# A change to a kernel

A Trainium2 kernel in Tile. Each change is traced through the code before it is run; then its result is given, and at the end why.

## The reference

~~~python
import numpy as np
def setup_inputs():
    B, S, N, D = (16, 4096, 2048, 512)
    return {'x': np.random.randn(B, S, D).astype(np.float32), 'indices': np.sort(np.stack([np.random.choice(S, N, replace=False) for _ in range(B)]), axis=1).astype(np.int64), 'w': np.random.randn(D, D).astype(np.float32)}
def reference(x, indices, w):
    B, S, D = x.shape
    N = indices.shape[1]
    b_idx = np.arange(B)[:, None]
    gathered = x[b_idx, indices, :].copy()
    cs = np.cumsum(gathered, axis=1)
    return np.matmul(cs, w).astype(np.float32)
import numpy as _np_drawn
_drawn = setup_inputs
def setup_inputs():
    _np_drawn.random.seed(137565180)
    return _drawn()
~~~

## The kernel

This version passes the check below.

~~~python
from contextlib import ExitStack
import concourse.bass as bass
import concourse.tile as tile
from concourse import bass_utils, mybir
from concourse._compat import with_exitstack
P = 128
FP32 = mybir.dt.float32
FP16 = mybir.dt.float16
U32 = mybir.dt.uint32
class Lane:
    def __init__(self, eng):
        self.eng = eng
        self.seen = {}
    def need(self, sem, value):
        if value > 0 and self.seen.get(sem.num, 0) < value:
            self.eng.wait_ge(sem, value)
            self.seen[sem.num] = value
@with_exitstack
def kernel_body(
    ctx: ExitStack,
    tc: tile.TileContext,
    x: bass.AP,
    indices: bass.AP,
    w: bass.AP,
    out: bass.AP,
):
    nc = tc.nc
    B, S, D = x.shape
    N = indices.shape[1]
    R = 2
    Q = P // R
    DC = D // P
    NT = N // P
    T = B * NT
    G = T // R
    GB = NT // R
    KI = T // P
    FIRST = 2 * R
    NG = 16
    NH = 4
    NA = 4
    NB = 2
    NC = 4
    NO = 8
    LOOP = 4
    AH = 2
    assert D == 512 and N % (R * P) == 0 and T % P == 0
    x_flat = x.rearrange("b s d -> (b s) d")
    const = ctx.enter_context(tc.tile_pool(name="const", bufs=1))
    ps = ctx.enter_context(tc.tile_pool(name="ps", bufs=1, space=bass.MemoryType.PSUM))
    idx_first = const.tile([P, FIRST, 2], U32)
    idx64 = const.tile([P, KI, 2 * P], U32)
    idxf = const.tile([P, KI, P], FP32)
    idxg = const.tile([P, KI, P], U32)
    w32 = const.tile([P, DC, D], FP32)
    w16 = const.tile([P, DC, D], FP16)
    ut = const.tile([P, R, Q], FP16)
    ident = const.tile([P, P], FP32)
    zeros = const.tile([P, D], FP16)
    spare = const.tile([P, 1], FP16)
    g32 = [const.tile([P, R, D], FP32, name=f"g32_{i}") for i in range(NG // R)]
    g16 = [const.tile([P, R, D], FP16, name=f"g16_{i}") for i in range(NH)]
    cst = [const.tile([P, DC, R, P], FP16, name=f"cst{i}") for i in range(NC)]
    ob = [const.tile([P, R, D], FP32, name=f"ob{i}") for i in range(NO)]
    pa = [ps.tile([P, DC, R, Q], FP32, name=f"pa{i}") for i in range(NA)]
    pb = [ps.tile([P, R, D], FP32, name=f"pb{i}") for i in range(NB)]
    ctx.enter_context(tc.tile_critical(no_gpsimd_drain=True))
    def sem(name):
        return tc.alloc_semaphore(name)
    s_z, s_ut, s_wc, s_if, s_pt, s_prep, s_c0, s_c1 = (
        sem(f"s_{n}") for n in ("z", "ut", "wc", "if", "pt", "prep", "c0", "c1")
    )
    s_first = [sem(f"s_first{k}") for k in range(2)]
    s_w = [sem(f"s_w{c}") for c in range(DC)]
    s_idx = [sem(f"s_idx{k}") for k in range(KI)]
    s_el = [sem(f"s_el{j}") for j in range(R)]
    s_ol = [sem(f"s_ol{j}") for j in range(R)]
    s_g = [sem(f"s_g{i}") for i in range(NG)]
    s_o = [sem(f"s_o{i}") for i in range(NO)]
    s_c = sem("s_c")
    s_a = sem("s_a")
    s_d = sem("s_d")
    s_b = sem("s_b")
    s_e = sem("s_e")
    pool, pe, dve, act, sp = (
        Lane(e) for e in (nc.gpsimd, nc.tensor, nc.vector, nc.scalar, nc.sync)
    )
    def gather(t):
        g, r = divmod(t, R)
        if g >= NG // R:
            pool.need(s_c0, R)
            pool.need(s_c, g - NG // R)
        if t < FIRST:
            pool.need(s_first[g], 16)
            ap = idx_first[:, t, 0:1]
        else:
            pool.need(s_prep, t // P + 1)
            ap = idxg[:, t // P, t % P : t % P + 1]
        nc.gpsimd.indirect_dma_start(
            out=g32[g % (NG // R)][:, r, :],
            out_offset=None,
            in_=x_flat,
            in_offset=bass.IndirectOffsetOnAxis(ap=ap, axis=0),
            element_offset=(t // NT) * S * D,
        ).then_inc(s_g[t % NG], 16)
    def cast(g):
        for t in range(R * g, R * g + R):
            act.need(s_g[t % NG], 16 * (t // NG + 1))
        act.need(s_a, R * (g - NH + 1))
        nc.scalar.copy(out=g16[g % NH][:], in_=g32[g % (NG // R)][:]).then_inc(s_c, 1)
    def cast_tile(t, done):
        g, r = divmod(t, R)
        act.need(s_g[t % NG], 16 * (t // NG + 1))
        act.need(s_a, R * (g - NH + 1))
        nc.scalar.copy(out=g16[g % NH][:, r], in_=g32[g % (NG // R)][:, r]).then_inc(done, 1)
    def sums(t, first=0):
        g, r = divmod(t, R)
        if isinstance(first, int):
            if g in (0, G - 1):
                pe.need(s_c1 if g else s_c0, r + 1)
            else:
                pe.need(s_c, g)
            pe.need(s_ut, 4)
            pe.need(s_d, t - NA + 1)
        elif r == 0:
            nc.tensor.wait_ge(s_c, first + g)
        for c in range(DC):
            mm = nc.tensor.matmul(
                out=pa[t % NA][:, c],
                lhsT=g16[g % NH][:, r, c * P : (c + 1) * P],
                rhs=ut[:],
                start=(c == 0),
                stop=(c == DC - 1),
            )
        mm.then_inc(s_a, 1)
    def carry(t):
        g, r = divmod(t, R)
        dve.need(s_b, R * (g - NC + 1))
        dve.need(s_a, t + 1)
        dst = cst[g % NC][:, :, :, r * Q : (r + 1) * Q]
        if t % NT == 0:
            nc.vector.tensor_copy(out=dst, in_=pa[t % NA][:]).then_inc(s_d, 1)
            return
        e = (r - 1) % R
        last = cst[(t - 1) // R % NC][:, :, R - 1, e * Q + Q - 1 : e * Q + Q]
        dve.need(s_d, t)
        nc.vector.tensor_tensor(
            out=dst,
            in0=pa[t % NA][:],
            in1=last.unsqueeze(2).broadcast_to([P, DC, R, Q]),
            op=mybir.AluOpType.add,
        ).then_inc(s_d, 1)
    def project(g, j, first=0):
        if isinstance(first, int):
            pe.need(s_wc, DC)
            pe.need(s_d, R * (g + 1))
            pe.need(s_e, g - NB + 1)
        elif j == 0:
            nc.tensor.wait_ge(s_d, R * first + R * (g + 1))
            nc.tensor.wait_ge(s_e, first + (g - NB + 1))
        for c in range(DC):
            mm = nc.tensor.matmul(
                out=pb[g % NB][:, j],
                lhsT=cst[g % NC][:, c, j, :],
                rhs=w16[:, c, :],
                start=(c == 0),
                stop=(c == DC - 1),
            )
        mm.then_inc(s_b, 1)
    def drain(g):
        act.need(s_o[g % NO], 16 * (g // NO))
        act.need(s_b, R * (g + 1))
        nc.scalar.copy(out=ob[g % NO][:], in_=pb[g % NB][:]).then_inc(s_e, 1)
    def store(g):
        b, h = divmod(g, GB)
        dst = out[b, h * R * P : (h + 1) * R * P, :].rearrange("(p j) d -> p j d", j=R)
        sp.need(s_e, g + 1)
        nc.sync.dma_start(out=dst, in_=ob[g % NO][:]).then_inc(s_o[g % NO], 16)
    def drain_last(j, lane, copy):
        g = G - 1
        lane.need(s_o[g % NO], 16 * (g // NO))
        lane.need(s_b, R * g + j + 1)
        copy(out=ob[g % NO][:, j], in_=pb[g % NB][:, j]).then_inc(s_el[j], 1)
    def store_last():
        b, h = divmod(G - 1, GB)
        dst = out[b, h * R * P : (h + 1) * R * P, :].rearrange("(p j) d -> p j d", j=R)
        for j in range(R):
            sp.need(s_el[j], 1)
            nc.sync.dma_start(out=dst[:, j], in_=ob[(G - 1) % NO][:, j]).then_inc(s_ol[j], 16)
    with nc.allow_non_contiguous_dma(reason="a few indices, one per partition"):
        for k, eng in enumerate((nc.sync, nc.scalar)):
            t = k * R
            eng.dma_start(
                out=idx_first[:, t : t + R, :],
                in_=indices[0, t * P : (t + R) * P]
                .bitcast(U32)
                .rearrange("(t p w) -> p t w", p=P, w=2),
            ).then_inc(s_first[k], 16)
    idx_rows = indices.bitcast(U32).rearrange("b (t q) -> (b t) q", q=2 * P)
    for k in range(KI):
        nc.sync.dma_start(
            out=idx64[:, k, :], in_=idx_rows[k * P : (k + 1) * P, :]
        ).then_inc(s_idx[k], 16)
    for c in range(DC):
        nc.sync.dma_start(out=w32[:, c, :], in_=w[c * P : (c + 1) * P, :]).then_inc(s_w[c], 16)
    for g in range(G - 1):
        store(g)
    store_last()
    for g in range(G - NO, G - 1):
        sp.need(s_o[g % NO], 16 * (g // NO + 1))
    for j in range(R):
        sp.need(s_ol[j], 16)
    nc.gpsimd.memset(ident[:], 1.0).then_inc(s_ut, 1)
    nc.gpsimd.memset(ut[:], 1.0).then_inc(s_ut, 1)
    pool.need(s_ut, 2)
    nc.gpsimd.affine_select(
        out=ident[:],
        in_=ident[:],
        compare_op=mybir.AluOpType.is_equal,
        fill=0.0,
        base=0,
        pattern=[[-1, P]],
        channel_multiplier=1,
    ).then_inc(s_ut, 1)
    nc.gpsimd.affine_select(
        out=ut[:],
        in_=ut[:],
        compare_op=mybir.AluOpType.is_ge,
        fill=0.0,
        base=0,
        pattern=[[1, R], [R, Q]],
        channel_multiplier=-1,
    ).then_inc(s_ut, 1)
    for t in range(T):
        gather(t)
    nc.gpsimd.drain()
    def busy(n):
        pe.need(s_z, 1)
        for _ in range(n):
            nc.tensor.matmul(
                out=pb[NB - 1][:, R - 1], lhsT=zeros[:, :P], rhs=zeros[:], start=True, stop=True
            )
    nc.vector.memset(zeros[:], 0.0).then_inc(s_z, 1)
    for k in range(KI):
        dve.need(s_idx[k], 16)
        nc.vector.tensor_copy(out=idxf[:, k, :], in_=idx64[:, k, 0::2]).then_inc(s_if, 1)
    busy(9)
    for k in range(KI):
        pe.need(s_ut, 3)
        pe.need(s_if, k + 1)
        nc.tensor.transpose(
            out=pb[k % NB][:, 0, :P], in_=idxf[:, k, :], identity=ident[:]
        ).then_inc(s_pt, 1)
    busy(10)
    for k in range(KI):
        dve.need(s_pt, k + 1)
        nc.vector.tensor_copy(out=idxg[:, k, :], in_=pb[k % NB][:, 0, :P]).then_inc(s_prep, 1)
    for c in range(DC // 2, DC):
        dve.need(s_w[c], 16)
        nc.vector.tensor_copy(out=w16[:, c, :], in_=w32[:, c, :]).then_inc(s_wc, 1)
    for t in range(T):
        carry(t)
    drain_last(0, dve, nc.vector.tensor_copy)
    def step(g, first=0):
        for j in range(R):
            project(g, j, first)
            if not isinstance(first, int) or g + AH < G:
                sums(R * (g + AH) + j, first)
    for t in range(R):
        sums(t)
    pe.need(s_prep, KI)
    for j in range(R):
        project(0, j)
        sums(R + j)
    for t in range(2 * R, R * (AH + 1)):
        sums(t)
    for g in range(1, LOOP):
        step(g)
    with nc.tensor.Fori(LOOP, G - LOOP, LOOP) as first:
        for g in range(LOOP):
            step(g, first)
    for g in range(G - LOOP, G - AH - 1):
        step(g)
    project(G - 3, 0)
    project(G - 3, 1)
    sums(T - 2)
    project(G - 2, 0)
    sums(T - 1)
    project(G - 2, 1)
    project(G - 1, 0)
    project(G - 1, 1)
    act.need(s_z, 1)
    nc.scalar.copy(out=spare[:], in_=zeros[:, :1])
    for c in range(DC // 2):
        act.need(s_w[c], 16)
        nc.scalar.copy(out=w16[:, c, :], in_=w32[:, c, :]).then_inc(s_wc, 1)
    for t in range(R):
        cast_tile(t, s_c0)
    for g in range(1, AH + 1):
        cast(g)
    for g in range(G - 1):
        if g + AH + 1 < G - 1:
            cast(g + AH + 1)
        elif g + AH + 1 == G - 1:
            for t in range(T - R, T):
                cast_tile(t, s_c1)
        drain(g)
    drain_last(1, act, nc.scalar.copy)
_INS = ['x', 'indices', 'w']
_OUTS = [((16, 2048, 512), 'float32')]
def kernel(**inputs):
    import numpy as _np
    import concourse.bacc as _bacc
    import concourse.tile as _tile
    from concourse import mybir as _mybir
    from concourse.bass_utils import run_bass_kernel_spmd as _run
    nc = _bacc.Bacc("TRN2", target_bir_lowering=False, num_devices=1)
    arrays, args = {}, []
    for name in _INS:
        a = _np.ascontiguousarray(inputs[name])
        if a.dtype.kind in "iu":
            a = a.astype(_np.int64)
        arrays[f"in_{name}_dram"] = a
        args.append(nc.dram_tensor(f"in_{name}_dram", a.shape, _mybir.dt.from_np(a.dtype), kind="ExternalInput").ap())
    for i, (shape, dtype) in enumerate(_OUTS):
        dt = _mybir.dt.from_np(_np.dtype(dtype))
        args.append(nc.dram_tensor(f"out_{i}_dram", shape, dt, kind="ExternalOutput").ap())
    with _tile.TileContext(nc) as tc:
        kernel_body(tc, *args)
    r = _run(nc, [arrays], core_ids=[0])
    got = tuple(r.results[0][f"out_{i}_dram"] for i in range(len(_OUTS)))
    return got[0]
~~~

## The check

Each version is built for the chip and then run in the instruction-level simulator with its race detector on. The run must end, and the outputs must be finite and agree with the reference within bounds. A version can fail by a data race, a semaphore race, a deadlock, NaN or inf, wrong values, a read of memory that it has not written, or a refusal by the build. The simulator fills memory that was never written with NaN and refuses most reads of bytes that still belong to an earlier tile. Tile gives a tile its slot at its first write; tiles of one tag take their slots in the order in which the code first writes them, while other ready work may be reordered; a deadlock over slots is found when the kernel is built.

## Change 1, to the kernel above

~~~diff
--- before.py
+++ after.py
@@ -38,13 +38,12 @@
     FIRST = 2 * R
     NG = 16
     NH = 4
-    NA = 4
+    NA = 2
     NB = 2
     NC = 4
     NO = 8
-    LOOP = 4
     AH = 2
-    assert D == 512 and N % (R * P) == 0 and T % P == 0
+    assert R == 2 and D == 512 and N % (R * P) == 0 and T % P == 0
     x_flat = x.rearrange("b s d -> (b s) d")
     const = ctx.enter_context(tc.tile_pool(name="const", bufs=1))
     ps = ctx.enter_context(tc.tile_pool(name="ps", bufs=1, space=bass.MemoryType.PSUM))
@@ -54,7 +53,7 @@
     idxg = const.tile([P, KI, P], U32)
     w32 = const.tile([P, DC, D], FP32)
     w16 = const.tile([P, DC, D], FP16)
-    ut = const.tile([P, R, Q], FP16)
+    ut = const.tile([P, R, P], FP16)
     ident = const.tile([P, P], FP32)
     zeros = const.tile([P, D], FP16)
     spare = const.tile([P, 1], FP16)
@@ -62,7 +61,7 @@
     g16 = [const.tile([P, R, D], FP16, name=f"g16_{i}") for i in range(NH)]
     cst = [const.tile([P, DC, R, P], FP16, name=f"cst{i}") for i in range(NC)]
     ob = [const.tile([P, R, D], FP32, name=f"ob{i}") for i in range(NO)]
-    pa = [ps.tile([P, DC, R, Q], FP32, name=f"pa{i}") for i in range(NA)]
+    pa = [ps.tile([P, DC, R, P], FP32, name=f"pa{i}") for i in range(NA)]
     pb = [ps.tile([P, R, D], FP32, name=f"pb{i}") for i in range(NB)]
     ctx.enter_context(tc.tile_critical(no_gpsimd_drain=True))
     def sem(name):
@@ -106,58 +105,44 @@
     def cast(g):
         for t in range(R * g, R * g + R):
             act.need(s_g[t % NG], 16 * (t // NG + 1))
-        act.need(s_a, R * (g - NH + 1))
         nc.scalar.copy(out=g16[g % NH][:], in_=g32[g % (NG // R)][:]).then_inc(s_c, 1)
     def cast_tile(t, done):
         g, r = divmod(t, R)
         act.need(s_g[t % NG], 16 * (t // NG + 1))
-        act.need(s_a, R * (g - NH + 1))
         nc.scalar.copy(out=g16[g % NH][:, r], in_=g32[g % (NG // R)][:, r]).then_inc(done, 1)
-    def sums(t, first=0):
+    def sums(t):
         g, r = divmod(t, R)
-        if isinstance(first, int):
-            if g in (0, G - 1):
-                pe.need(s_c1 if g else s_c0, r + 1)
-            else:
-                pe.need(s_c, g)
-            pe.need(s_ut, 4)
-            pe.need(s_d, t - NA + 1)
-        elif r == 0:
-            nc.tensor.wait_ge(s_c, first + g)
+        if g in (0, G - 1):
+            pe.need(s_c1 if g else s_c0, r + 1)
+        else:
+            pe.need(s_c, g)
+        pe.need(s_d, g - NA + 1)
         for c in range(DC):
             mm = nc.tensor.matmul(
-                out=pa[t % NA][:, c],
+                out=pa[g % NA][:, c] if r == 0 else pa[g % NA][:, c, :, Q:],
                 lhsT=g16[g % NH][:, r, c * P : (c + 1) * P],
-                rhs=ut[:],
-                start=(c == 0),
-                stop=(c == DC - 1),
+                rhs=ut[:] if r == 0 else ut[:, :, :Q],
+                start=(r == 0 and c * R * P % D == 0),
+                stop=(r == R - 1 and (c + 1) * R * P % D == 0),
             )
-        mm.then_inc(s_a, 1)
-    def carry(t):
-        g, r = divmod(t, R)
-        dve.need(s_b, R * (g - NC + 1))
-        dve.need(s_a, t + 1)
-        dst = cst[g % NC][:, :, :, r * Q : (r + 1) * Q]
-        if t % NT == 0:
-            nc.vector.tensor_copy(out=dst, in_=pa[t % NA][:]).then_inc(s_d, 1)
+        if r == R - 1:
+            mm.then_inc(s_a, 1)
+    def carry(g):
+        dve.need(s_a, g + 1)
+        dst = cst[g % NC]
+        if g % GB == 0:
+            nc.vector.tensor_copy(out=dst[:], in_=pa[g % NA][:]).then_inc(s_d, 1)
             return
-        e = (r - 1) % R
-        last = cst[(t - 1) // R % NC][:, :, R - 1, e * Q + Q - 1 : e * Q + Q]
-        dve.need(s_d, t)
+        last = cst[(g - 1) % NC][:, :, R - 1, P - 1 : P]
+        dve.need(s_d, g)
         nc.vector.tensor_tensor(
-            out=dst,
-            in0=pa[t % NA][:],
-            in1=last.unsqueeze(2).broadcast_to([P, DC, R, Q]),
+            out=dst[:],
+            in0=pa[g % NA][:],
+            in1=last.unsqueeze(2).broadcast_to([P, DC, R, P]),
             op=mybir.AluOpType.add,
         ).then_inc(s_d, 1)
-    def project(g, j, first=0):
-        if isinstance(first, int):
-            pe.need(s_wc, DC)
-            pe.need(s_d, R * (g + 1))
-            pe.need(s_e, g - NB + 1)
-        elif j == 0:
-            nc.tensor.wait_ge(s_d, R * first + R * (g + 1))
-            nc.tensor.wait_ge(s_e, first + (g - NB + 1))
+    def project(g, j):
+        pe.need(s_d, min(g + 1 + j, G) if g else 1)
         for c in range(DC):
             mm = nc.tensor.matmul(
                 out=pb[g % NB][:, j],
@@ -166,10 +151,10 @@
                 start=(c == 0),
                 stop=(c == DC - 1),
             )
-        mm.then_inc(s_b, 1)
+        if j == R - 1 or g == G - 1:
+            mm.then_inc(s_b, 1)
     def drain(g):
-        act.need(s_o[g % NO], 16 * (g // NO))
-        act.need(s_b, R * (g + 1))
+        act.need(s_b, g + 1)
         nc.scalar.copy(out=ob[g % NO][:], in_=pb[g % NB][:]).then_inc(s_e, 1)
     def store(g):
         b, h = divmod(g, GB)
@@ -179,7 +164,7 @@
     def drain_last(j, lane, copy):
         g = G - 1
         lane.need(s_o[g % NO], 16 * (g // NO))
-        lane.need(s_b, R * g + j + 1)
+        lane.need(s_b, g + j + 1)
         copy(out=ob[g % NO][:, j], in_=pb[g % NB][:, j]).then_inc(s_el[j], 1)
     def store_last():
         b, h = divmod(G - 1, GB)
@@ -228,7 +213,7 @@
         compare_op=mybir.AluOpType.is_ge,
         fill=0.0,
         base=0,
-        pattern=[[1, R], [R, Q]],
+        pattern=[[1, R], [R, P]],
         channel_multiplier=-1,
     ).then_inc(s_ut, 1)
     for t in range(T):
@@ -251,42 +236,39 @@
         nc.tensor.transpose(
             out=pb[k % NB][:, 0, :P], in_=idxf[:, k, :], identity=ident[:]
         ).then_inc(s_pt, 1)
-    busy(10)
+    busy(5)
     for k in range(KI):
         dve.need(s_pt, k + 1)
         nc.vector.tensor_copy(out=idxg[:, k, :], in_=pb[k % NB][:, 0, :P]).then_inc(s_prep, 1)
     for c in range(DC // 2, DC):
         dve.need(s_w[c], 16)
         nc.vector.tensor_copy(out=w16[:, c, :], in_=w32[:, c, :]).then_inc(s_wc, 1)
-    for t in range(T):
-        carry(t)
+    for g in range(G):
+        carry(g)
     drain_last(0, dve, nc.vector.tensor_copy)
-    def step(g, first=0):
-        for j in range(R):
-            project(g, j, first)
-            if not isinstance(first, int) or g + AH < G:
-                sums(R * (g + AH) + j, first)
+    pe.need(s_ut, 4)
     for t in range(R):
         sums(t)
     pe.need(s_prep, KI)
+    pe.need(s_wc, DC)
     for j in range(R):
         project(0, j)
         sums(R + j)
     for t in range(2 * R, R * (AH + 1)):
         sums(t)
-    for g in range(1, LOOP):
-        step(g)
-    with nc.tensor.Fori(LOOP, G - LOOP, LOOP) as first:
-        for g in range(LOOP):
-            step(g, first)
-    for g in range(G - LOOP, G - AH - 1):
-        step(g)
+    for g in range(1, G - AH - 1):
+        for j in range(R):
+            sums(R * (g + AH) + j)
+            project(g, j)
+    pe.need(s_e, G - NB - 2)
     project(G - 3, 0)
     project(G - 3, 1)
     sums(T - 2)
+    pe.need(s_e, G - NB - 1)
     project(G - 2, 0)
     sums(T - 1)
     project(G - 2, 1)
+    pe.need(s_e, G - NB)
     project(G - 1, 0)
     project(G - 1, 1)
     act.need(s_z, 1)
@@ -299,6 +281,7 @@
     for g in range(1, AH + 1):
         cast(g)
     for g in range(G - 1):
+        act.need(s_o[g % NO], 16 * (g // NO))
         if g + AH + 1 < G - 1:
             cast(g + AH + 1)
         elif g + AH + 1 == G - 1:
~~~

### Trace

**Step 1, the hunks in order.**
- Constants: NA goes from 4 to 2, LOOP is removed, and R == 2 is asserted.
- `ut` becomes [128, 2, 128] FP16. `pa` becomes [128, 4, 2, 128] FP32.
- `cast` and `cast_tile` lose their s_a waits, which guarded g16.
- `sums` has new operands, flags and counts. s_a now rises once per group.
- `carry` works per group and loses its s_b wait, which guarded cst.
- `project` loses its s_wc and s_e waits. Its s_d wait becomes `min(g + 1 + j, G) if g else 1`, and s_b rises once per group, twice for the last.
- `drain` waits for s_b >= g + 1. Its s_o wait moves into the ACT loop ahead of the cast.
- `drain_last` waits for `g + j + 1`.
- The affine pattern is widened, `busy(10)` becomes `busy(5)`, and the Fori is unrolled with sums before project. Three s_e waits are placed in the tail.

**Step 2, space and banks.** T = 256, G = 128, GB = 8. One `pa` tile is 4·2·128·4 = 4096 bytes, two banks, and two of them take four. One `pb` tile is 2·512·4 = 4096 bytes, and two of them take four. The sum is exactly eight banks. SBUF grows by 256 bytes per partition for `ut`, on a total near 100 KiB.

**Step 3, is the arithmetic the same?** `pattern=[[1, R], [R, P]]` with multiplier -1 keeps one where j + 2q >= k, for positions 0 to 255. For r = 0, output column (j, q) sums rows k <= 2q + j, and every position from 128 up receives the whole first tile. For r = 1 the rows are 128 + k. The output `pa[g % NA][:, c, :, Q:]` holds positions 128 + 2q' + j and `ut[:, :, :Q]` gives j + 2q' >= k. Both sides are [128, 2, 64]. The last position is j = 1, q = 127, which is what `[:, :, R - 1, P - 1 : P]` reads. Batches restart at g % 8 == 0, which matches GB. The FP16 rounding of the carry now happens once per 256 rows instead of once per 128.

**Step 4, do the start flags clear something live?** c·256 % 512 is 0 for c = 0 and 2, each the first matmul in its bank. The Trainium skill's PSUM page says `first_mm` clears the bits of the whole bank and that a later matmul without it overwrites where the bit is clear. So c = 1 and c = 3 at r = 0 overwrite, and their bits become set. At r = 1 no start is given, so columns Q: are added to. Project matmuls in between go to `pb` banks. The result is right in both banks.

**Step 5, is `pa` reused too early with two buffers?** `pe.need(s_d, g - NA + 1)`: sums of g = 2 waits for s_d >= 1, meaning carry(0) has read pa[0]. g = 60 waits for 59, carry(58). g = 127 waits for 126, carry(125). `carry` waits for s_a >= g + 1, raised by the last matmul of r = 1; matmuls complete in program order. No overlap is left.

**Step 6, g16 without the s_a wait.** Can cast(g + 3) overwrite g16[(g - 1) % 4] before sums of g - 1 have read it? ACT runs cast(g + 3) after drain(g - 1), which waited for `act.need(s_b, g + 1)` with that g, so s_b >= g. That increment comes from project(g - 1, 1), which follows the sums of g - 1 on PE and itself needed s_d >= g, hence s_a >= g. First case: cast(4) comes after drain(0), s_b >= 1. Last case: the cast_tiles of 127 come after drain(123), s_b >= 124. cast(1) to cast(3) fill fresh slots. Ordered by drain's s_b wait.

**Step 7, cst without the s_b wait.** carry(g) writes cst[g % 4], last read by project(g - 4) and, as the carry source, by carry(g - 3). s_a >= g + 1 means the sums of g, r = 1, completed. They are issued in loop trip g - 2, behind project(g - 2, 0), so project(g - 4) is complete. For g = 4 that is trip 2, after project(0). For g = 127, sums(255) follows project(126, 0). carry(g - 3) is covered by `dve.need(s_d, g)`; at g % 8 == 0 the wait by carry(g - 1) for g - 1 covers it too.

**Step 8, `pb` without the s_e wait.** This is the riskiest place: project(g) writes pb[g % 2], which drain(g - 2) reads on ACT. In trip g, `sums(R * (g + AH) + j)` stands ahead of project and waits for s_c >= g + 2, raised by cast(g + 2). ACT issues cast(g + 2) in its iteration g - 1, after drain(g - 2). The skill states that ScalarE's queue is strict FIFO, so cast(g + 2) finishing puts drain(g - 2) before it. Trip 2: s_c >= 4, cast(4) follows drain(0). Trip 124: s_c >= 126, cast(126) follows drain(122). Trip 1 uses pb[1], whose transpose was read before `pe.need(s_prep, KI)`.

In the tail the group's last sums use s_c1, and explicit waits stand: 124 for project(125) needs drain(123), 125 for project(126) needs drain(124), 126 for project(127) needs drain(125). Each matches, since s_e = g + 1 after drain(g).

**Step 9, counts and hangs.** project(0, 1) waits only for s_d >= 1, before sums(3) is issued. project(g, 1) waits for g + 2, and the sums of g + 1 are already issued. project(126, 1) waits for 128, after sums(255). s_b reaches 127 after project(126, 1), then 128 and 129, matching drain_last's 128 and 129. drain(124) needs s_b >= 125, issued in trip 124, so the wait for s_e >= 125 can be met. The cast for trip g needs its gathers and drain(g - 2), hence project(g - 2). The earlier s_o wait at g is for store(g - 8), whose drain is long done. No cycle appears.

**Step 10, remaining places.** `pe.need(s_ut, 4)` precedes the first sums and `pe.need(s_wc, DC)` precedes the first project; PE keeps both. drain_last(0) on DVE reads bank j = 0 of pb[1] while PE writes bank j = 1, so the banks differ. `tensor_tensor` has one PSUM input and one SBUF input, with three free dimensions each. `busy(5)` writes pb[1][:, 1], apart from the [:, 0] banks DVE reads. No use of LOOP remains.

**Step 11, weighing.** Each removed wait has a replacing chain with matching counts. The riskiest access is project's write of pb[g % 2] against drain(g - 2). It is closed by `pe.need(s_c, g)` in the preceding sums together with ACT's order; the residue is whether the detector credits that order. A pass is expected.

Verdict before the run: it passes the check (chance of passing: 88 in 100).

### Result

The version passed the check. It also gave the right result on a Trainium2 chip.

## Why change 1 passed

A near version deadlocked:

~~~text
DeadlockException: Deadlock detected!
simulate(): machine quiescent with 41 timeline(s) still parked — deadlock:
  core 0 I-110: parked on SemWait { wait: SyncWait { sync_type: semaphore, id: 148, ant_name: Some("s_e"), wait_mode: sem_ge_imm, wait_value: Some(1), wait_reg: None }, receive_overhead_ns: 0 }
  core 0 I-1310: parked on SemWait { wait: SyncWait { sync_type: semaphore, id: 145, ant_name: Some("s_a"), wait_mode: sem_ge_imm, wait_value: Some(2), wait_reg: None }, receive_overhead_ns: 11 }
  core 0 I-1702: parked on SemWait { wait: SyncWait { sync_type: semaphore, id: 146, ant_name: Some("s_d"), wait_mode: sem_ge_imm, wait_value: Some(2), wait_reg: None }, receive_overhead_ns: 29 }
~~~

From that version to this one:

~~~diff
--- before.py
+++ after.py
@@ -143,5 +143,5 @@
         ).then_inc(s_d, 1)
     def project(g, j):
-        pe.need(s_d, min(g + 1 + j, G))
+        pe.need(s_d, min(g + 1 + j, G) if g else 1)
         for c in range(DC):
             mm = nc.tensor.matmul(
@@ -261,7 +261,9 @@
             sums(R * (g + AH) + j)
             project(g, j)
+    pe.need(s_e, G - NB - 2)
     project(G - 3, 0)
     project(G - 3, 1)
     sums(T - 2)
+    pe.need(s_e, G - NB - 1)
     project(G - 2, 0)
     sums(T - 1)
~~~

The easiest place to break is `project(0, 1)`. PE issues `project(0, j)` and then `sums(R + j)`, so project(0, 1) stands ahead of sums(3), the last matmuls of group 1. Only r = 1 raises s_a, and carry(1) needs `dve.need(s_a, g + 1)`, that is 2. A wait there for s_d >= 2 would need work queued behind itself on PE.

The near version had exactly that: `min(g + 1 + j, G)` gives 2 at g = 0, j = 1. Its message shows waits on s_d for 2, s_a for 2 and s_e for 1: likely PE at project(0, 1), DVE at carry(1), and SP at store(0), since drain(0) never ran. The passing line, `min(g + 1 + j, G) if g else 1`, asks only for carry(0), which writes all of cst that project(0, 1) reads. From g = 1 the sums of group g + 1 are already issued, so g + 2 can be met; at g = 127 the value is capped at 128. The rule comes from the code and the message: a wait on an in-order queue must not need a later instruction of that queue.

The second hunk keeps pb reuse ordered in the tail: 124 before project(125), 125 before project(126). The near run stopped before reaching it, so a version without those waits is not run.

The trace in hindsight. Step 9 decided the hang question: "project(0, 1) waits only for s_d >= 1, before sums(3) is issued"; the near version's wait for 2 shows the cost of one more. Step 8 carried the pb ordering, with recounted pairs s_c >= 4 after drain(0) and s_c >= 126 after drain(122). Step 11's doubt whether the detector credits ScalarE's order is settled for the simulator by the pass; the chip gave the right result as well. No step rested on left-out lines.

To carry over. When a semaphore is made to rise once per group instead of once per tile, check at the prologue that each wait's value can be reached by instructions already issued ahead of it on the same in-order queue.
